# A change to a kernel

A Trainium2 kernel in Tile. Each change is traced through the code before it is run; then its result is given, and at the end why.

## The inputs

From the reference program:

~~~python
D_MODEL = 1024
BATCH = 1
SEQ = 1024
DEPTH = 1
POOL_WINDOWS = (2, 4, 8, 16)
N_POOL_GROUPS = len(POOL_WINDOWS)
POOL_GROUP_DIM = D_MODEL // 8
POOL_W = N_POOL_GROUPS * POOL_GROUP_DIM
FOX_HEADS = 8
FOX_HEAD_DIM = 64
FOX_W = FOX_HEADS * FOX_HEAD_DIM
Q_BLOCK = 128
OFF_POOL = 0
OFF_Q = OFF_POOL + POOL_W
OFF_K = OFF_Q + FOX_W
OFF_V = OFF_K + FOX_W
OFF_F = OFF_V + FOX_W
OFF_GP = OFF_F + FOX_HEADS
OFF_GF = OFF_GP + D_MODEL
IN_W = OFF_GF + D_MODEL
N_MEM = 256
X_HEADS = 4
X_HEAD_DIM = 128
X_W = X_HEADS * X_HEAD_DIM
D_FF = 2816
CONV_WIDTH = 3
RMS_EPS = 1e-6
kernel_name = "hybrid_pool_fox_memxattn_convffn"
_drawn_inputs = setup_inputs
def setup_inputs(seed: int = 0) -> dict:
    key = jax.random.key(seed)
    ks = jax.random.split(key, 32)
    L, D = DEPTH, D_MODEL
    f32 = jnp.float32
    def nrm(k, shape, fan_in):
        return jax.random.normal(k, shape, f32) * (fan_in ** -0.5)
    def gain(k):
        return 1.0 + 0.05 * jax.random.normal(k, (L, D), f32)
    b_forget = (jnp.linspace(1.0, 5.0, FOX_HEADS, dtype=f32)[None, :]
                + 0.1 * jax.random.normal(ks[5], (L, FOX_HEADS), f32))
    return {
        "x": jax.random.normal(ks[0], (BATCH, SEQ, D), f32),
        "mem": jax.random.normal(ks[1], (BATCH, N_MEM, D), f32),
        "mix_pre_g": gain(ks[2]),
        "mix_post_g": gain(ks[3]),
        "w_in": nrm(ks[4], (L, D, IN_W), D),
        "b_forget": b_forget,
        "pool_w": nrm(ks[6], (L, N_POOL_GROUPS, POOL_GROUP_DIM, POOL_GROUP_DIM), POOL_GROUP_DIM),
        "pool_scale": 1.0 + 0.1 * jax.random.normal(ks[7], (L, POOL_W), f32),
        "w_pool_br": nrm(ks[8], (L, POOL_W, D), POOL_W),
        "w_fox_br": nrm(ks[9], (L, FOX_W, D), FOX_W),
        "w_mix_out": nrm(ks[10], (L, D, D), D),
        "xa_pre_g": gain(ks[11]),
        "xa_post_g": gain(ks[12]),
        "mem_g": gain(ks[13]),
        "w_xq": nrm(ks[14], (L, D, X_W), D),
        "w_xkv": nrm(ks[15], (L, D, 2 * X_W), D),
        "w_xo": nrm(ks[16], (L, X_W, D), X_W),
        "ffn_pre_g": gain(ks[17]),
        "ffn_post_g": gain(ks[18]),
        "w_up": nrm(ks[19], (L, D, 2 * D_FF), D),
        "conv_w": nrm(ks[20], (L, CONV_WIDTH, 2 * D_FF), CONV_WIDTH),
        "conv_b": 0.01 * jax.random.normal(ks[21], (L, 2 * D_FF), f32),
        "w_down": nrm(ks[22], (L, D_FF, D), D_FF),
    }
def setup_inputs(seed=0):
    import zlib
    import numpy as np
    out = dict(_drawn_inputs(seed))
    spreads = {}
    factors = {'conv_b': 7.643}
    for name, (base, spread) in spreads.items():
        noise = np.random.default_rng([zlib.crc32(name.encode()), seed]).standard_normal(out[name].shape)
        drawn = base * np.exp(spread * noise) if base else spread * noise
        out[name] = __import__('jax').numpy.asarray(drawn.astype(out[name].dtype))
    for name, factor in factors.items():
        out[name] = (out[name] * factor).astype(out[name].dtype)
    return out
~~~

## The kernel

This version passes the check below.

~~~python
import math
from contextlib import ExitStack
import concourse.bass as bass
import concourse.tile as tile
from concourse import mybir
from concourse.masks import make_identity
from concourse._compat import with_exitstack
F32 = mybir.dt.float32
F32R = mybir.dt.float32r
BF16 = mybir.dt.bfloat16
AF = mybir.ActivationFunctionType
ALU = mybir.AluOpType
AX = mybir.AxisListType
P = 128
S = 1024
D = 1024
M = 256
NH = 8
DH = 64
XH = 4
FF = 2816
NJ = FF // P
KT = D // P
NT = S // P
EPS = 1e-6
NEG = -1e30
WINDOWS = (2, 4, 8, 16)
VF = 4 * DH + NH
@with_exitstack
def hybrid_kernel(ctx, tc, out, x, mem, gains, b_forget, w_fm, w_v0, w_v1, pool_w, pool_scale,
                  w_pool_br, w_fox_br, w_mix_out, w_xq, w_xk, w_xv, w_xo, w_up, conv_w, conv_b,
                  w_down):
    nc = tc.nc
    const = ctx.enter_context(tc.tile_pool(name="const", bufs=1))
    sm = ctx.enter_context(tc.tile_pool(name="sm", bufs=16))
    hp = ctx.enter_context(tc.tile_pool(name="hp", bufs=4))
    wp = ctx.enter_context(tc.tile_pool(name="wp", bufs=2))
    ap = ctx.enter_context(tc.tile_pool(name="ap", bufs=28))
    ps = ctx.enter_context(tc.tile_pool(name="ps", bufs=4, space=bass.MemoryType.PSUM))
    dram = ctx.enter_context(tc.tile_pool(name="dram", bufs=1, space=bass.MemoryType.DRAM))
    mix_post_g, mix_pre_g, xa_pre_g, xa_post_g, mem_g, ffn_pre_g, ffn_post_g = (
        gains[k] for k in ("mix_post", "mix_pre", "xa_pre", "xa_post", "mem", "ffn_pre", "ffn_post"))
    uid = [0]
    def nm(s):
        uid[0] += 1
        return f"{s}_{uid[0]}"
    def slot(shape=(P, 1024), dt=F32, s="a"):
        return ap.tile(list(shape), dt, tag="A", name=nm(s))
    def hslot(s="h"):
        return hp.tile([P, KT, 512], F32R, tag="H", name=nm(s))
    def small(cols=1, s="s"):
        return sm.tile([P, cols], F32, tag=f"s{cols}", name=nm(s))
    wide = [ps.tile([P, 1024], F32, tag=f"w{i}", name=f"wide{i}", bufs=1) for i in range(2)]
    banks = [ps.tile([P, 512], F32, tag=f"b{i}", name=f"bank{i}", bufs=1) for i in range(4)]
    rings = {}
    def ring(**kinds):
        rings.clear()
        for k, ids in kinds.items():
            rings[k] = [list(ids), 0]
    def bank(kind="q"):
        r = rings[kind]
        r[1] += 1
        return banks[r[0][(r[1] - 1) % len(r[0])]]
    wcount = [0]
    def wbank():
        wcount[0] += 1
        return wide[(wcount[0] - 1) % 2]
    def halves(w):
        return [w[:, :512], w[:, 512:]]
    ring(q=(0, 1, 2, 3))
    def f32(a):
        return a.bitcast(F32)
    def split(hi, lo, src):
        nc.scalar.activation(hi, src, AF.Copy)
        nc.vector.tensor_tensor(lo, src, f32(hi), ALU.subtract)
    def column_halves(k2, n):
        return w_mix_out[k2][:, :, n * 512:(n + 1) * 512]
    stream = [w_fm[4 + h] for h in range(NH)] + [w_fm[i] for i in (3, 2, 1, 0)]
    for first, br in ((12, w_pool_br), (20, w_fox_br)):
        for m in range(8):
            stream += [w_fm[first + m], br[m]]
    for half in range(2):
        stream += [column_halves(k2, n) for n in range(2) for k2 in range(4)]
    stream += [w_xk[i] for i in range(XH)] + [w_xv[i] for i in range(4)] + [w_xq[i] for i in range(XH)]
    for j in range(NJ):
        stream += [w_up[j], w_up[NJ + j]]
    stream += [w_down[j * P:(j + 1) * P, :] for n in (NJ, NJ - 4) for j in range(n)]
    issued, taken = [], [0]
    def issue():
        src = stream[len(issued)]
        cols = 1
        for d in src.shape[1:]:
            cols *= d
        raw = wp.tile([P, 1024], F32, tag="wr", name=nm("wr"))
        hi = wp.tile([P, 1024], F32R, tag="wh", name=nm("wh"))
        lo = wp.tile([P, 1024], F32R, tag="wl", name=nm("wl"))
        dst = raw[:, :cols]
        if len(src.shape) == 3:
            dst = dst.rearrange("p (k n) -> p k n", k=src.shape[1])
        nc.sync.dma_start(out=dst, in_=src)
        split(hi[:, :cols], lo[:, :cols], raw[:, :cols])
        issued.append((hi, lo))
    def wload():
        while len(issued) < min(taken[0] + 2, len(stream)):
            issue()
        taken[0] += 1
        return issued[taken[0] - 1]
    def mm3(o, lh, ll, rh, rl, start, stop):
        nc.tensor.matmul(o, lh, rh, start=start, stop=False)
        nc.tensor.matmul(o, lh, rl, start=False, stop=False)
        nc.tensor.matmul(o, ll, rh, start=False, stop=stop)
    ident = const.tile([P, P], F32, name="ident")
    make_identity(nc, ident)
    identb = const.tile([P, P], BF16, name="identb")
    nc.vector.tensor_copy(identb, ident)
    maskb = const.tile([P, P], BF16, name="maskb")
    nc.gpsimd.memset(maskb, 0.0)
    nc.gpsimd.affine_select(out=maskb, in_=maskb, compare_op=ALU.is_ge, fill=NEG, base=0,
                            pattern=[[-1, P]], channel_multiplier=1)
    mhalf = const.tile([P, 1], F32, name="mhalf")
    nc.gpsimd.memset(mhalf, -0.5)
    rcnt = const.tile([P, 16], F32, name="rcnt")
    for t in range(16):
        nc.gpsimd.memset(rcnt[:, t:t + 1], 1.0 / (t + 1))
    zf = const.tile([P, NT, NH], F32, name="zf")
    def gain_tile(g, eng=None):
        t = slot(s="g")
        (eng or nc.sync).dma_start(out=t, in_=g.partition_broadcast(P))
        return t
    def rstd_of(ss):
        ms = small()
        nc.gpsimd.tensor_scalar(ms, ss, 1.0 / D, EPS, ALU.mult, ALU.add)
        r = small()
        nc.gpsimd.tensor_tensor(r, ms, mhalf, ALU.pow)
        return r
    def norm_to(h, src, g):
        ss = small()
        nc.scalar.activation(h, src, AF.Square, accum_out=ss)
        r = rstd_of(ss)
        nc.vector.scalar_tensor_tensor(h, src, r, g, ALU.mult, ALU.mult)
    def transpose_pair(pair, dst, cols):
        for k2 in range(KT // 2):
            b = bank("q").rearrange("p (k t) -> p k t", k=2)
            for kk in range(2):
                for t in range(2):
                    nc.tensor.transpose(b[:, kk, t * P:(t + 1) * P],
                                        pair[t][:, (2 * k2 + kk) * P:(2 * k2 + kk + 1) * P], ident)
            hi, lo = dst(k2)
            split(hi, lo, b)
    def feature_major(w, hT, o, halves=(0, 1), nk=KT, off=0):
        wh, wl = w
        for k in range(nk):
            ks = slice((off + k) * P, (off + k + 1) * P)
            st, sp = k == 0, k == nk - 1
            for h in halves:
                nc.tensor.matmul(o[h], wh[:, ks], hT[h][0][:, k], start=st, stop=False)
            for h in halves:
                nc.tensor.matmul(o[h], wh[:, ks], hT[h][1][:, k], start=False, stop=False)
            for h in halves:
                nc.tensor.matmul(o[h], wl[:, ks], hT[h][0][:, k], start=False, stop=sp)
    h1 = [(hslot(), hslot()) for _ in range(2)]
    xr = [slot(s="x") for _ in range(3)]
    nc.sync.dma_start(out=xr[0], in_=x[:P, :])
    g = gain_tile(mix_pre_g, nc.scalar)
    nc.sync.dma_start(out=xr[1], in_=x[P:2 * P, :])
    hr = [slot(s="hn") for _ in range(4)]
    wv = [(slot(dt=F32R, s="wvh"), slot(dt=F32R, s="wvl")) for _ in range(4)]
    vt = [[slot((P, 2, 4, P), F32R, s="v") for _ in range(4)] for _ in range(2)]
    def load_wv(src, n):
        raws = [slot(s="wvr") for c in range(4)]
        for c in range(4):
            nc.sync.dma_start(out=raws[c][:, :2 * n], in_=src[c])
        for c in range(4):
            raw = raws[c]
            split(wv[c][0][:, :2 * n], wv[c][1][:, :2 * n], raw[:, :2 * n])
    def v_tile(t, half, n):
        hh, tt = h1[t // 4], slice((t % 4) * P, (t % 4 + 1) * P)
        o = wbank()
        for k in range(KT):
            wh, wl = (w[:, (k % 2) * n:(k % 2 + 1) * n] for w in wv[k // 2])
            mm3(o[:, :n], hh[0][:, k, tt], hh[1][:, k, tt], wh, wl, k == 0, k == KT - 1)
        ov = o[:, :256].rearrange("p (h d) -> p h d", d=DH)
        v = vt[half][t // 2][:, t % 2]
        split(v[:, :, :DH], v[:, :, DH:], ov)
        if half == 0:
            nc.vector.tensor_add(zf[:, t], o[:, 256:256 + NH], bf_bc)
    bf_bc = const.tile([P, NH], F32, name="bf_bc")
    nc.gpsimd.dma_start(out=bf_bc, in_=b_forget.partition_broadcast(P))
    psc = const.tile([P, 4], F32, name="psc")
    nc.gpsimd.dma_start(out=psc, in_=pool_scale)
    cwt = const.tile([P, 3, 2 * NJ], F32, name="cwt")
    nc.gpsimd.dma_start(out=cwt, in_=conv_w)
    cbt = const.tile([P, 2 * NJ], F32, name="cbt")
    nc.gpsimd.dma_start(out=cbt, in_=conv_b)
    for t in range(NT):
        xt, h = xr[t % 3], hr[t % 4]
        if t > 1:
            nc.sync.dma_start(out=xt, in_=x[t * P:(t + 1) * P, :])
        norm_to(h, xt, g)
        if t == 1:
            load_wv(w_v0, VF)
        if t % 2:
            half, c0 = t // 4, (t % 4 - 1) * P
            transpose_pair((hr[(t - 1) % 4], h),
                           lambda k2: tuple(h1[half][j][:, 2 * k2:2 * k2 + 2, c0:c0 + 256] for j in range(2)),
                           None)
            v_tile(t - 1, 0, VF)
            v_tile(t, 0, VF)
    def tiny(s):
        return sm.tile([P, NT * NH], F32, tag="tiny", name=nm(s), bufs=5)
    zz = zf.rearrange("p t h -> p (t h)")
    e_, s_, q_, d_, s2_ = (tiny(t) for t in ("e", "s", "q", "d", "s2"))
    m_ = e_
    nc.vector.scalar_tensor_tensor(d_, zz, -1.0, zz, ALU.mult, ALU.max)
    nc.scalar.activation(e_, d_, AF.Exp, scale=-1.0)
    nc.vector.tensor_scalar(d_, e_, 2.0, None, ALU.add)
    nc.vector.reciprocal(d_, d_)
    nc.vector.tensor_tensor(s_, e_, d_, ALU.mult)
    nc.vector.tensor_tensor(s2_, s_, s_, ALU.mult)
    nc.vector.tensor_scalar(q_, s2_, 1.0 / 17, None, ALU.mult)
    for k in range(7, 0, -1):
        nc.vector.scalar_tensor_tensor(q_, q_, 1.0 / (2 * k + 1), s2_, ALU.add, ALU.mult)
    nc.vector.scalar_tensor_tensor(q_, q_, 1.0, s_, ALU.add, ALU.mult)
    nc.vector.tensor_scalar(m_, zz, 0.0, None, ALU.min)
    lf = d_
    nc.vector.scalar_tensor_tensor(lf, q_, -2.0, m_, ALU.mult, ALU.add)
    lfv = lf.rearrange("p (t h) -> p t h", h=NH)
    cs = slot((P, S), F32R, s="cs")
    ct = slot((NH, S), F32, s="ct")
    qk = slot((P, 2, 512), F32R, s="qk")
    qksc = const.tile([P, 1], F32, name="qksc")
    nc.gpsimd.memset(qksc[:DH], DH ** -0.5)
    nc.gpsimd.memset(qksc[DH:], 1.0)
    on8 = slot((NH, 512), F32, s="on8")
    nc.gpsimd.memset(on8, 1.0)
    for hf in range(2):
        b = bank("q")
        for t in range(4):
            nc.tensor.transpose(b[:NH, t * P:(t + 1) * P], lfv[:, hf * 4 + t], ident)
        nc.vector.tensor_tensor_scan(ct[:, hf * 512:(hf + 1) * 512], on8, b[:NH], 0.0 if hf == 0 else ct[:, 511:512],
                                     ALU.mult, ALU.add)
    nc.vector.tensor_copy(cs[0:NH], ct)
    nc.vector.tensor_tensor(cs[32:32 + NH], ct, f32(cs[0:NH]), ALU.subtract)
    nc.vector.tensor_scalar(cs[64:64 + NH], f32(cs[0:NH]), -1.0, None, ALU.mult)
    nc.vector.tensor_scalar(cs[96:96 + NH], f32(cs[32:32 + NH]), -1.0, None, ALU.mult)
    load_wv(w_v1, 256)
    for t in range(NT):
        v_tile(t, 1, 256)
    qs = [slot((P, S), F32R, s="qs") for _ in range(2)]
    qe = [slot((P, S), F32R, s="qe") for _ in range(2)]
    kd = [slot((P, S), F32R, s="kd") for _ in range(2)]
    ke = [slot((P, S), F32R, s="ke") for _ in range(2)]
    pr = [slot(s="pr") for _ in range(2)]
    ptr = [[slot((P, 4, 256), F32R, s="pt") for _ in range(2)] for _ in range(3)]
    pcount, ptcount = [0], [0]
    o_raw = [None] * 4
    for j in range(2):
        nc.gpsimd.memset(f32(qe[j][DH:DH + 4]), 1.0)
        nc.gpsimd.memset(f32(ke[j][DH:DH + 4]), 1.0)
    ring(t=(0, 1), m=(2,), j=(3,))
    LEAD = 6
    def project(h):
        j = h % 2
        wh, wl = wload()
        for hf in range(2):
            c = slice(hf * 512, (hf + 1) * 512)
            b = bank("j")
            for k in range(KT):
                ks = slice(k * P, (k + 1) * P)
                mm3(b, wh[:, ks], wl[:, ks], h1[hf][0][:, k], h1[hf][1][:, k], k == 0, k == KT - 1)
                if k < KT - 1:
                    yield
            if hf == 0:
                nc.sync.dma_start(out=f32(qe[j][DH + 2:DH + 3]), in_=f32(cs[h:h + 1]))
                nc.sync.dma_start(out=f32(qe[j][DH + 3:DH + 4]), in_=f32(cs[32 + h:33 + h]))
                nc.sync.dma_start(out=f32(ke[j][DH:DH + 1]), in_=f32(cs[64 + h:65 + h]))
                nc.sync.dma_start(out=f32(ke[j][DH + 1:DH + 2]), in_=f32(cs[96 + h:97 + h]))
            qkh, qkl = qk[:, 0, :], qk[:, 1, :]
            nc.scalar.activation(qkh, b, AF.Copy, scale=qksc)
            nc.vector.scalar_tensor_tensor(qkl, b, qksc, f32(qkh), ALU.mult, ALU.subtract)
            for dst, src in ((qs[j][:DH, c], qkh[:DH]), (kd[j][:DH, c], qkh[DH:]), (qs[j][DH:, c], qkl[:DH]),
                             (kd[j][DH:, c], qkh[DH:]), (qe[j][:DH, c], qkh[:DH]), (ke[j][:DH, c], qkl[DH:])):
                nc.sync.dma_start(out=f32(dst), in_=f32(src))
            yield
    def softmax_rows(h, i, sums):
        j = h % 2
        n = (i + 1) * P
        qt = slice(i * P, (i + 1) * P)
        b = wbank()
        for c0 in range(0, n, 512):
            w = max(min(n - c0, 512), 256)
            bo = b[:, c0:c0 + w]
            nc.tensor.matmul(bo, qs[j][:, qt], kd[j][:, c0:c0 + w], start=True, stop=False)
            last = c0 + w >= n
            nc.tensor.matmul(bo, qe[j][:DH + 4, qt], ke[j][:DH + 4, c0:c0 + w], start=False, stop=not last)
            if last:
                nc.tensor.matmul(b[:, n - P:n], identb, maskb, start=False, stop=True)
        mx = small()
        nc.vector.tensor_reduce(mx, b[:, :n], AX.X, ALU.max, negate=True)
        pt = pr[pcount[0] % len(pr)]
        pcount[0] += 1
        nc.scalar.activation(pt[:, :n], b[:, :n], AF.Exp, bias=mx, accum_out=sums)
        return pt
    rd = dram.tile([NH // 2, 2, S], F32, name="rd")
    def normalise(hp_, sums):
        r = sm.tile([P, 2 * NT], F32, tag="rs", name=nm("rs"), bufs=2)
        nc.vector.reciprocal(r, sums.rearrange("p a t -> p (a t)"))
        b = bank("m")
        nc.tensor.transpose(b[:2 * NT, :P], r, ident)
        rt = sm.tile([2 * NT, P], F32, tag="rt", name=nm("rt"), bufs=1)
        nc.vector.tensor_copy(rt, b[:2 * NT, :P])
        nc.sync.dma_start(out=rd[hp_].rearrange("a (t p) -> (a t) p", p=P), in_=rt)
        rb = slot(s="rb")
        for a in range(2):
            nc.sync.dma_start(out=rb[a * DH:(a + 1) * DH], in_=rd[hp_, a].partition_broadcast(DH))
        nc.vector.tensor_mul(o_raw[hp_], o_raw[hp_], rb)
    def step(gen, n):
        for _ in range(n):
            next(gen, None)
    step(project(0), 99)
    us = {}
    def pool_inputs(gi):
        wh, wl = wload()
        us[gi] = slot(s="u")
        for hf in range(2):
            c = slice(hf * 512, (hf + 1) * 512)
            b = bank("j")
            for k in range(KT):
                ks = slice(k * P, (k + 1) * P)
                mm3(b, wh[:, ks], wl[:, ks], h1[hf][0][:, k], h1[hf][1][:, k], k == 0, k == KT - 1)
                if k < KT - 1:
                    yield
            nc.scalar.activation(us[gi][:, c], b, AF.Copy)
            yield
    fill = [project(h) for h in range(1, NH)] + [pool_inputs(3), pool_inputs(2)]
    filler = (u for f in fill for u in f)
    step(filler, LEAD)
    for h in range(NH):
        if h % 2 == 0:
            o_raw[h // 2] = slot(s="o")
            sums = sm.tile([P, 2, NT], F32, tag="sums", name=nm("sums"), bufs=2)
        for c in range(4):
            ng = c // 2 + 1
            pts = []
            for _ in range(ng):
                pts.append(ptr[ptcount[0] % 3])
                ptcount[0] += 1
            for j in range(2):
                nc.gpsimd.memset(f32(pts[-1][j][:, (2 * c + 1) % 4, :P]), 0.0)
            for i in (2 * c, 2 * c + 1):
                pt = softmax_rows(h, i, sums[:, h % 2, i:i + 1])
                step(filler, 2)
                qh = slice((i % 2) * P, (i % 2 + 1) * P)
                for g4 in range(ng):
                    ks = [k for k in range(4 * g4, 4 * g4 + 4) if k <= i]
                    b = bank("t").rearrange("p (k t) -> p k t", t=P)
                    for a, k in enumerate(ks):
                        nc.tensor.transpose(b[:, a], pt[:, k * P:(k + 1) * P], ident)
                    a = len(ks)
                    split(pts[g4][0][:, :a, qh], pts[g4][1][:, :a, qh], b[:, :a])
            o = bank("m")
            nk = 2 * c + 2
            for k in range(nk):
                v = vt[h // 4][k // 2][:, k % 2, h % 4]
                for j in range(2):
                    nc.tensor.matmul(o[:, :256], v, pts[k // 4][j][:, k % 4], start=k + j == 0,
                                     stop=k == nk - 1 and j == 1)
            dst = o_raw[h // 2][DH * (h % 2):DH * (h % 2) + DH, c * 256:(c + 1) * 256]
            t64 = sm.tile([DH, 256], F32, tag="t64", name=nm("t64"), bufs=2)
            nc.scalar.activation(t64, o[:DH, :256], AF.Copy)
            nc.vector.tensor_add(dst, t64, o[DH:, :256])
        if h % 2 == 1:
            normalise(h // 2, sums)
    ring(q=(0, 1), j=(2, 3))
    mixed = [(slot((P, S), F32R, s="mxh"), slot((P, S), F32R, s="mxl")) for _ in range(4)]
    pwh, pwl = (slot((P, 512), F32R, s="pw") for _ in range(2))
    pwr = slot(s="pwr")
    nc.sync.dma_start(out=pwr[:, :512], in_=pool_w)
    split(pwh, pwl, pwr[:, :512])
    def pooled(gi):
        win, u = WINDOWS[gi], us[gi]
        cur, sh = u, 1
        bufs = [slot(s="ws"), slot(s="ws")]
        lv = 0
        while sh < win:
            to = bufs[lv % 2]
            nc.vector.tensor_copy(to[:, :sh], cur[:, :sh])
            nc.vector.tensor_add(to[:, sh:], cur[:, sh:], cur[:, :S - sh])
            cur, sh, lv = to, sh * 2, lv + 1
        pld = bufs[lv % 2]
        nc.vector.scalar_tensor_tensor(pld[:, win - 1:], cur[:, win - 1:], 1.0 / win, u[:, win - 1:],
                                       ALU.mult, ALU.subtract)
        nc.vector.tensor_tensor(pld[:, :win - 1], cur[:, :win - 1], rcnt[:, :win - 1], ALU.mult)
        nc.vector.tensor_tensor(pld[:, :win - 1], pld[:, :win - 1], u[:, :win - 1], ALU.subtract)
        ph, pl = slot((P, S), F32R, s="ph"), slot((P, S), F32R, s="pl")
        split(ph, pl, pld)
        return ph, pl
    def mix_group(gi, pld):
        ph, pl = pld
        gs = slice(gi * P, (gi + 1) * P)
        for hf in range(2):
            c = slice(hf * 512, (hf + 1) * 512)
            b = bank()
            mm3(b, pwh[:, gs], pwl[:, gs], ph[:, c], pl[:, c], True, True)
            nc.scalar.activation(mixed[gi][0][:, c], b, AF.Copy, scale=psc[:, gi:gi + 1])
            nc.vector.scalar_tensor_tensor(mixed[gi][1][:, c], b, psc[:, gi:gi + 1], f32(mixed[gi][0][:, c]),
                                           ALU.mult, ALU.subtract)
    t1 = [slot(s="t1") for _ in range(8)]
    def gate():
        w = wload()
        og = wbank()
        feature_major(w, h1, halves(og))
        sg = slot(s="sg")
        nc.scalar.activation(sg, og, AF.Sigmoid)
        return sg
    def branch(m, sg, src, combine):
        br = wload()
        ob = [bank("q"), bank("q")]
        for k in range(4):
            ks = slice(k * P, (k + 1) * P)
            for hf in range(2):
                c = slice(hf * 512, (hf + 1) * 512)
                mm3(ob[hf], br[0][:, ks], br[1][:, ks], src[k][0][:, c], src[k][1][:, c], k == 0, k == 3)
        for hf in range(2):
            combine(m, slice(hf * 512, (hf + 1) * 512), sg, ob[hf])
    def put(m, c, sg, b):
        nc.vector.tensor_mul(t1[m][:, c], b, sg[:, c])
    def add(m, c, sg, b):
        nc.vector.tensor_mul(sg[:, c], b, sg[:, c])
        nc.vector.tensor_add(t1[m][:, c], t1[m][:, c], sg[:, c])
    step(filler, 99)
    pl3, pl2 = pooled(3), pooled(2)
    step(pool_inputs(1), 99)
    step(pool_inputs(0), 99)
    mix_group(3, pl3)
    pl1 = pooled(1)
    mix_group(2, pl2)
    pl0 = pooled(0)
    sg = gate()
    mix_group(1, pl1)
    mix_group(0, pl0)
    ring(q=(0, 1, 2, 3))
    for m in range(8):
        if m:
            sg = gate()
        branch(m, sg, mixed, put)
    ofox = []
    for j in range(4):
        hi, lo = slot((P, S), F32R, s="oh"), slot((P, S), F32R, s="ol")
        split(hi, lo, o_raw[j])
        ofox.append((hi, lo))
    for m in range(8):
        sg = gate()
        branch(m, sg, ofox, add)
        if m == 2:
            gm = gain_tile(mem_g)
            mT = [(slot((P, 4, M), F32R, s="mth"), slot((P, 4, M), F32R, s="mtl")) for _ in range(2)]
            mn = []
            for t in range(2):
                mt = slot(s="m")
                hm = slot(s="mn")
                nc.sync.dma_start(out=mt, in_=mem[t * P:(t + 1) * P, :])
                norm_to(hm, mt, gm)
                mn.append(hm)
        if m == 4:
            transpose_pair(mn, lambda k2: tuple(mT[k2 // 2][j][:, 2 * (k2 % 2):2 * (k2 % 2) + 2, :]
                                                for j in range(2)), None)
    x1d = dram.tile([S, D], F32, name="x1d")
    x2d = dram.tile([S, D], F32, name="x2d")
    def post_norm_add(yg, ss, xt):
        r = rstd_of(ss)
        nc.vector.scalar_tensor_tensor(xt, yg, r, xt, ALU.mult, ALU.add)
    def sum2(s2):
        s1 = small()
        nc.gpsimd.tensor_add(s1, s2[:, 0:1], s2[:, 1:2])
        return s1
    g_post, g_pre = gain_tile(mix_post_g), gain_tile(xa_pre_g)
    h2 = [(hslot(), hslot()) for _ in range(2)]
    msr = [slot((P, 2, 512), F32R, s="ms") for _ in range(2)]
    for half in range(2):
        c = slice(half * 512, (half + 1) * 512)
        ys = [slot(s="y") for _ in range(4)]
        s2s = [small(2, s="ss") for _ in range(4)]
        junk = slot((P, 512), s="junk")
        for n in range(2):
            acc = [h for w in wide for h in halves(w)] if n == 0 else banks
            for k2 in range(KT // 2):
                wh, wl = wload()
                for kk in range(2):
                    k = 2 * k2 + kk
                    msp = msr[k % 2]
                    split(msp[:, 0], msp[:, 1], t1[k][:, c])
                    ns = slice(kk * 512, (kk + 1) * 512)
                    for t in range(4):
                        tt = slice(t * P, (t + 1) * P)
                        mm3(acc[t], msp[:, 0, tt], msp[:, 1, tt], wh[:, ns], wl[:, ns], k == 0, k == KT - 1)
            for t in range(4):
                nc.scalar.activation(junk, acc[t], AF.Square, accum_out=s2s[t][:, n:n + 1])
                ns = slice(n * 512, (n + 1) * 512)
                nc.vector.tensor_mul(ys[t][:, ns], acc[t], g_post[:, ns])
        for t in range(4):
            tg = half * 4 + t
            xt = slot(s="xr")
            nc.sync.dma_start(out=xt, in_=x[tg * P:(tg + 1) * P, :])
            post_norm_add(ys[t], sum2(s2s[t]), xt)
            nc.sync.dma_start(out=x1d[tg * P:(tg + 1) * P, :], in_=xt)
            norm_to(ys[t], xt, g_pre)
            if t % 2:
                transpose_pair((ys[t - 1], ys[t]),
                               lambda k2: tuple(h2[half][j][:, 2 * k2:2 * k2 + 2, (t - 1) * P:(t + 1) * P]
                                                for j in range(2)), None)
    kx = [slot((P, XH, M), F32R, s="kx") for _ in range(2)]
    for h in range(XH):
        w = wload()
        b = wbank()
        for k in range(KT):
            ks = slice(k * P, (k + 1) * P)
            mh, ml = (mT[k // 4][j][:, k % 4] for j in range(2))
            mm3(b[:, :M], w[0][:, ks], w[1][:, ks], mh, ml, k == 0, k == KT - 1)
        split(kx[0][:, h], kx[1][:, h], b[:, :M])
    vx = [slot((P, 2, 512), F32R, s="vx") for _ in range(2)]
    acc = halves(wbank())
    for c in range(4):
        w = wload()
        for t in range(2):
            for kk in range(2):
                k = 2 * c + kk
                mh, ml = (mT[k // 4][j][:, k % 4, t * P:(t + 1) * P] for j in range(2))
                ns = slice(kk * 512, (kk + 1) * 512)
                mm3(acc[t], mh, ml, w[0][:, ns], w[1][:, ns], k == 0, k == KT - 1)
    for t in range(2):
        split(vx[0][:, t], vx[1][:, t], acc[t])
    scale = 1.0 / math.sqrt(P)
    xq = [[slot((P, 2, 512), F32R, s="xq") for _ in range(XH)] for _ in range(2)]
    def xquery(h):
        wh, wl = wload()
        o = halves(wbank())
        for k in range(KT):
            ks = slice(k * P, (k + 1) * P)
            for hf in range(2):
                mm3(o[hf], wh[:, ks], wl[:, ks], h2[hf][0][:, k], h2[hf][1][:, k], k == 0, k == KT - 1)
            if k < KT - 1:
                yield
        for hf in range(2):
            nc.scalar.activation(xq[hf][h][:, 0], o[hf], AF.Copy, scale=scale)
            nc.vector.scalar_tensor_tensor(xq[hf][h][:, 1], o[hf], scale, f32(xq[hf][h][:, 0]),
                                           ALU.mult, ALU.subtract)
        yield
    step(xquery(0), 99)
    step(xquery(1), 99)
    filler = (u for h in (2, 3) for u in xquery(h))
    woh, wol = hslot("woh"), hslot("wol")
    wohv, wolv = (w.rearrange("p k n -> p (k n)").rearrange("p (k n) -> p k n", k=4) for w in (woh, wol))
    def load_wo():
        for k in range(4):
            raw = wp.tile([P, 1024], F32, tag="wr", name=nm("wr"))
            nc.sync.dma_start(out=raw, in_=w_xo[k * P:(k + 1) * P, :])
            split(wohv[:, k], wolv[:, k], raw)
    h3 = [(hslot(), hslot()) for _ in range(2)]
    pxr = [slot((P, 2, 2, M), s="px") for _ in range(2)]
    pxn = [0]
    ring(s=(0, 1), t=(2,), a=(3,), q=(0, 1))
    def xscores(pair, t):
        half, tt = t // 4, slice((t % 4) * P, (t % 4 + 1) * P)
        px = pxr[pxn[0] // 2 % 2][:, pxn[0] % 2]
        pxn[0] += 1
        mx, sums, r = small(2), small(2), small(2)
        b = bank("s").rearrange("p (h m) -> p h m", h=2)
        for a in range(2):
            h = 2 * pair + a
            mm3(b[:, a], xq[half][h][:, 0, tt], xq[half][h][:, 1, tt], kx[0][:, h], kx[1][:, h], True, True)
        nc.vector.tensor_reduce(mx, b, AX.X, ALU.max, negate=True)
        for a in range(2):
            nc.scalar.activation(px[:, a], b[:, a], AF.Exp, bias=mx[:, a:a + 1], accum_out=sums[:, a:a + 1])
        nc.vector.reciprocal(r, sums)
        for a in range(2):
            nc.vector.tensor_scalar(px[:, a], px[:, a], r[:, a:a + 1], None, ALU.mult)
        return px
    def xtranspose(t, px, pT):
        qc = slice((t % 2) * P, (t % 2 + 1) * P)
        b = bank("t").rearrange("p (h m t) -> p h m t", h=2, m=2)
        for a in range(2):
            for mt in range(2):
                nc.tensor.transpose(b[:, a, mt], px[:, a, mt * P:(mt + 1) * P], ident)
        for a in range(2):
            split(pT[a][:, 0, :, qc], pT[a][:, 1, :, qc], b[:, a])
    def xvalues(pair, pT):
        ox = slot((P, 2, 2, 256), F32R, s="ox")
        for a in range(2):
            h = 2 * pair + a
            b = bank("a")[:, :256]
            hs = slice(h * P, (h + 1) * P)
            for mt in range(2):
                mm3(b, vx[0][:, mt, hs], vx[1][:, mt, hs], pT[a][:, 0, mt], pT[a][:, 1, mt], mt == 0, mt == 1)
            split(ox[:, a, 0], ox[:, a, 1], b)
        return ox
    def new_pT():
        return [slot((P, 2, 2, 256), F32R, s="pT") for _ in range(2)]
    pT0 = []
    for t in range(NT):
        px = xscores(0, t)
        step(filler, 2)
        if t % 2 == 0:
            pT0.append(new_pT())
        xtranspose(t, px, pT0[-1])
        if t == 3:
            load_wo()
    g_post, g_pre = gain_tile(xa_post_g), gain_tile(ffn_pre_g)
    junk = slot(s="junk")
    def xout(q4, ox):
        yr = []
        for t in range(2):
            tt = slice(t * P, (t + 1) * P)
            tg = 2 * q4 + t
            xt = slot(s="xr")
            nc.sync.dma_start(out=xt, in_=x1d[tg * P:(tg + 1) * P, :])
            y = slot(s="y")
            yr.append(y)
            b = wbank()
            for k in range(XH):
                for n in range(2):
                    ns = slice(n * 512, (n + 1) * 512)
                    o = ox[k // 2][:, k % 2]
                    mm3(b[:, ns], o[:, 0, tt], o[:, 1, tt], wohv[:, k, ns], wolv[:, k, ns], k == 0, k == 3)
            ss = small()
            nc.scalar.activation(junk, b, AF.Square, accum_out=ss)
            nc.vector.tensor_mul(y, b, g_post)
            post_norm_add(y, ss, xt)
            nc.sync.dma_start(out=x2d[tg * P:(tg + 1) * P, :], in_=xt)
            norm_to(y, xt, g_pre)
        return yr
    def xtrans(q4, yr):
        c0 = (q4 % 2) * 256
        transpose_pair(yr, lambda k2: tuple(h3[q4 // 2][j][:, 2 * k2:2 * k2 + 2, c0:c0 + 256] for j in range(2)), None)
    yrs = []
    pxs = [xscores(1, t) for t in (0, 1)]
    ox0 = [xvalues(0, pT0[0])]
    pT1 = new_pT()
    for t in (0, 1):
        xtranspose(t, pxs[t], pT1)
    for q4 in range(4):
        if q4 < 3:
            pxs = [xscores(1, 2 * q4 + 2 + t) for t in (0, 1)]
            ox0.append(xvalues(0, pT0[q4 + 1]))
        ox1 = xvalues(1, pT1)
        yrs.append(xout(q4, (ox0[q4], ox1)))
        if q4 < 3:
            pT1 = new_pT()
            for t in (0, 1):
                xtranspose(t, pxs[t], pT1)
        if q4 in (1, 2):
            xtrans(q4 - 1, yrs[q4 - 1])
    act = [slot(s="act") for _ in range(NJ)]
    cg = [slot(s="cg") for _ in range(2)]
    ring(q=(0, 1), u=(2, 3, 0, 1))
    def conv(dst, o, m, hf, zt):
        w0, w1, w2 = (cwt[:, i, m:m + 1] for i in range(3))
        b, d = o[hf], dst[:, hf * 512:(hf + 1) * 512]
        nc.scalar.activation(d, b, AF.Identity, bias=cbt[:, m:m + 1], scale=w2)
        nc.vector.scalar_tensor_tensor(d[:, 1:], b[:, :511], w1, d[:, 1:], ALU.mult, ALU.add)
        nc.vector.scalar_tensor_tensor(d[:, 2:], b[:, :510], w0, d[:, 2:], ALU.mult, ALU.add)
        if hf == 0:
            nc.vector.tensor_copy(zt, b[:, 510:512])
        else:
            nc.vector.scalar_tensor_tensor(d[:, 0:1], zt[:, 1:2], w1, d[:, 0:1], ALU.mult, ALU.add)
            nc.vector.scalar_tensor_tensor(d[:, 0:2], zt, w0, d[:, 0:2], ALU.mult, ALU.add)
    def conv_wide(dst, b, m):
        w0, w1, w2 = (cwt[:, i, m:m + 1] for i in range(3))
        nc.scalar.activation(dst, b, AF.Identity, bias=cbt[:, m:m + 1], scale=w2)
        nc.vector.scalar_tensor_tensor(dst[:, 1:], b[:, :S - 1], w1, dst[:, 1:], ALU.mult, ALU.add)
        nc.vector.scalar_tensor_tensor(dst[:, 2:], b[:, :S - 2], w0, dst[:, 2:], ALU.mult, ALU.add)
    for j in range(NJ):
        gt, ut = cg[j % 2], act[j]
        wg = wload()
        wu = wload()
        og = wbank()
        ou = [bank("u"), bank("u")]
        zt = small(2, s="zt")
        if j == 0:
            for hf in range(2):
                feature_major(wg, h3, halves(og), (hf,))
                feature_major(wu, h3, ou, (hf,))
                if hf == 0:
                    xtrans(2, yrs[2])
                    xtrans(3, yrs[3])
                conv(ut, ou, NJ + j, hf, zt)
            conv_wide(gt, og, j)
        else:
            feature_major(wg, h3, halves(og))
            conv_wide(gt, og, j)
            feature_major(wu, h3, ou)
            for hf in range(2):
                conv(ut, ou, NJ + j, hf, zt)
        nc.scalar.activation(gt, gt, AF.Gelu_apprx_tanh)
        nc.vector.tensor_mul(ut, ut, gt)
    g_post = gain_tile(ffn_post_g)
    junk = slot((P, 512), s="junk")
    asr = [slot((P, 2, 512), F32R, s="as") for _ in range(2)]
    LAST = 4
    wdl = [hslot("wd") for _ in range(2)]
    wdv = [w.rearrange("p k n -> p (k n)").rearrange("p (k n) -> p k n", k=LAST) for w in wdl]
    for half in range(2):
        c = slice(half * 512, (half + 1) * 512)
        acc = [halves(wide[0]), halves(wide[1]), banks[2:], banks[:2]]
        nk = NJ if half == 0 else NJ - LAST
        for j in range(nk):
            w = wload()
            sp = asr[j % 2]
            split(sp[:, 0], sp[:, 1], act[j][:, c])
            for t in range(4):
                tt = slice(t * P, (t + 1) * P)
                for n in range(2):
                    ns = slice(n * 512, (n + 1) * 512)
                    mm3(acc[t][n], sp[:, 0, tt], sp[:, 1, tt], w[0][:, ns], w[1][:, ns], j == 0, j == NJ - 1)
        sps = []
        if half == 1:
            for j in range(nk, NJ):
                raw = wp.tile([P, 1024], F32, tag="wr", name=nm("wr"))
                nc.sync.dma_start(out=raw, in_=w_down[j * P:(j + 1) * P, :])
                split(wdv[0][:, j - nk], wdv[1][:, j - nk], raw)
                sp = slot((P, 2, 512), F32R, s="asl")
                split(sp[:, 0], sp[:, 1], act[j][:, c])
                sps.append(sp)
        ys, s2s = [slot(s="y") for _ in range(4)], [small(2, s="ss") for _ in range(4)]
        for t in range(4):
            tt = slice(t * P, (t + 1) * P)
            for n in range(2):
                ns = slice(n * 512, (n + 1) * 512)
                for i, sp in enumerate(sps):
                    mm3(acc[t][n], sp[:, 0, tt], sp[:, 1, tt], wdv[0][:, i, ns], wdv[1][:, i, ns],
                        False, i == LAST - 1)
                nc.scalar.activation(junk, acc[t][n], AF.Square, accum_out=s2s[t][:, n:n + 1])
                nc.vector.tensor_mul(ys[t][:, ns], acc[t][n], g_post[:, ns])
        for t in range(4):
            tg = half * 4 + t
            xt = slot(s="xr")
            nc.sync.dma_start(out=xt, in_=x2d[tg * P:(tg + 1) * P, :])
            post_norm_add(ys[t], sum2(s2s[t]), xt)
            nc.sync.dma_start(out=out[tg * P:(tg + 1) * P, :], in_=xt)
def _chunks(w, cols):
    import numpy as np
    K = w.shape[0]
    w = w.reshape(K // P, P, w.shape[1] // P, P).transpose(2, 1, 0, 3)
    return np.ascontiguousarray(w.reshape(w.shape[0], P, K))
def kernel(**inputs):
    import numpy as np
    import concourse.bacc as bacc
    from concourse.bass_utils import run_bass_kernel_spmd
    a = {k: np.asarray(v) for k, v in inputs.items()}
    w_in = a["w_in"][0]
    order = list(range(512))
    for h in range(NH):
        order += list(range(512 + h * DH, 512 + (h + 1) * DH))
        order += list(range(1024 + h * DH, 1024 + (h + 1) * DH))
    order += list(range(2056, 4104))
    w_fm = _chunks(w_in[:, order], P)
    def rows2(w):
        n = w.shape[1]
        return np.ascontiguousarray(w.reshape(4, 2, P, n).transpose(0, 2, 1, 3).reshape(4, P, 2 * n))
    v0 = list(range(1536, 1792)) + list(range(2048, 2056))
    arrays = {
        "x": a["x"][0], "mem": a["mem"][0], "b_forget": a["b_forget"],
        "w_fm": w_fm, "w_v0": rows2(w_in[:, v0]), "w_v1": rows2(w_in[:, 1792:2048]),
        "pool_w": a["pool_w"][0].transpose(1, 0, 2).reshape(P, 512),
        "pool_scale": a["pool_scale"][0].reshape(4, P).T,
        "w_pool_br": _chunks(a["w_pool_br"][0], P), "w_fox_br": _chunks(a["w_fox_br"][0], P),
        "w_mix_out": a["w_mix_out"][0].reshape(4, 2, P, D).transpose(0, 2, 1, 3),
        "w_xq": _chunks(a["w_xq"][0], P),
        "w_xk": _chunks(a["w_xkv"][0][:, :512], P),
        "w_xv": rows2(a["w_xkv"][0][:, 512:]),
        "w_xo": a["w_xo"][0],
        "w_up": _chunks(a["w_up"][0], P),
        "conv_w": a["conv_w"][0].reshape(3, 2 * NJ, P).transpose(2, 0, 1),
        "conv_b": a["conv_b"][0].reshape(2 * NJ, P).T,
        "w_down": a["w_down"][0],
    }
    gnames = ("mix_pre", "mix_post", "xa_pre", "xa_post", "mem", "ffn_pre", "ffn_post")
    for n in gnames:
        arrays["g_" + n] = a[n + "_g"]
    nc = bacc.Bacc("TRN2", target_bir_lowering=False, num_devices=1)
    feeds, args = {}, {}
    for n, v in arrays.items():
        v = np.ascontiguousarray(v)
        feeds["in_" + n] = v
        args[n] = nc.dram_tensor("in_" + n, v.shape, F32, kind="ExternalInput").ap()
    out = nc.dram_tensor("out", (S, D), F32, kind="ExternalOutput").ap()
    gains = {n: args.pop("g_" + n) for n in gnames}
    for n in gnames:
        gains[n] = gains[n].rearrange("a d -> (a d)")
    args["b_forget"] = args["b_forget"].rearrange("a d -> (a d)")
    with tile.TileContext(nc) as tc:
        hybrid_kernel(tc, out, gains=gains, **args)
    r = run_bass_kernel_spmd(nc, [feeds], core_ids=[0])
    return r.results[0]["out"].reshape(1, S, D)
~~~

## The check

Each version is built for the chip and then run in the instruction-level simulator with its race detector on. The run must end, and the outputs must be finite and agree with the reference within bounds. A version can fail by a data race, a semaphore race, a deadlock, NaN or inf, wrong values, a read of memory that it has not written, or a refusal by the build. The simulator fills memory that was never written with NaN and refuses most reads of bytes that still belong to an earlier tile. Tile gives a tile its slot at its first write; tiles of one tag take their slots in the order in which the code first writes them, while other ready work may be reordered; a deadlock over slots is found when the kernel is built.

## Change 1, to the kernel above

~~~diff
--- before.py
+++ after.py
@@ -86,6 +86,8 @@
         stream += [w_up[j], w_up[NJ + j]]
     stream += [w_down[j * P:(j + 1) * P, :] for n in (NJ, NJ - 4) for j in range(n)]
     issued, taken = [], [0]
+    def in_order(dma):
+        tc.keep_in_program_order(dma)
     def issue():
         src = stream[len(issued)]
         cols = 1
@@ -97,7 +99,9 @@
         dst = raw[:, :cols]
         if len(src.shape) == 3:
             dst = dst.rearrange("p (k n) -> p k n", k=src.shape[1])
-        nc.sync.dma_start(out=dst, in_=src)
+        dma = nc.sync.dma_start(out=dst, in_=src)
+        if len(issued) < 2:
+            in_order(dma)
         split(hi[:, :cols], lo[:, :cols], raw[:, :cols])
         issued.append((hi, lo))
     def wload():
@@ -160,16 +164,17 @@
                 nc.tensor.matmul(o[h], wl[:, ks], hT[h][0][:, k], start=False, stop=sp)
     h1 = [(hslot(), hslot()) for _ in range(2)]
     xr = [slot(s="x") for _ in range(3)]
-    nc.sync.dma_start(out=xr[0], in_=x[:P, :])
-    g = gain_tile(mix_pre_g, nc.scalar)
-    nc.sync.dma_start(out=xr[1], in_=x[P:2 * P, :])
+    in_order(nc.sync.dma_start(out=xr[0], in_=x[:P, :]))
+    g = slot(s="g")
+    in_order(nc.sync.dma_start(out=g, in_=mix_pre_g.partition_broadcast(P)))
+    in_order(nc.sync.dma_start(out=xr[1], in_=x[P:2 * P, :]))
     hr = [slot(s="hn") for _ in range(4)]
     wv = [(slot(dt=F32R, s="wvh"), slot(dt=F32R, s="wvl")) for _ in range(4)]
     vt = [[slot((P, 2, 4, P), F32R, s="v") for _ in range(4)] for _ in range(2)]
     def load_wv(src, n):
         raws = [slot(s="wvr") for c in range(4)]
         for c in range(4):
-            nc.sync.dma_start(out=raws[c][:, :2 * n], in_=src[c])
+            in_order(nc.sync.dma_start(out=raws[c][:, :2 * n], in_=src[c]))
         for c in range(4):
             raw = raws[c]
             split(wv[c][0][:, :2 * n], wv[c][1][:, :2 * n], raw[:, :2 * n])
@@ -195,7 +200,7 @@
     for t in range(NT):
         xt, h = xr[t % 3], hr[t % 4]
         if t > 1:
-            nc.sync.dma_start(out=xt, in_=x[t * P:(t + 1) * P, :])
+            in_order(nc.sync.dma_start(out=xt, in_=x[t * P:(t + 1) * P, :]))
         norm_to(h, xt, g)
         if t == 1:
             load_wv(w_v0, VF)
@@ -206,6 +211,7 @@
                            None)
             v_tile(t - 1, 0, VF)
             v_tile(t, 0, VF)
+    load_wv(w_v1, 256)
     def tiny(s):
         return sm.tile([P, NT * NH], F32, tag="tiny", name=nm(s), bufs=5)
     zz = zf.rearrange("p t h -> p (t h)")
@@ -243,7 +249,6 @@
     nc.vector.tensor_tensor(cs[32:32 + NH], ct, f32(cs[0:NH]), ALU.subtract)
     nc.vector.tensor_scalar(cs[64:64 + NH], f32(cs[0:NH]), -1.0, None, ALU.mult)
     nc.vector.tensor_scalar(cs[96:96 + NH], f32(cs[32:32 + NH]), -1.0, None, ALU.mult)
-    load_wv(w_v1, 256)
     for t in range(NT):
         v_tile(t, 1, 256)
     qs = [slot((P, S), F32R, s="qs") for _ in range(2)]
@@ -722,6 +727,9 @@
                 split(sp[:, 0], sp[:, 1], act[j][:, c])
                 sps.append(sp)
         ys, s2s = [slot(s="y") for _ in range(4)], [small(2, s="ss") for _ in range(4)]
+        xts = [slot(s="xr") for _ in range(4)]
+        for t in range(4):
+            nc.sync.dma_start(out=xts[t], in_=x2d[(half * 4 + t) * P:(half * 4 + t + 1) * P, :])
         for t in range(4):
             tt = slice(t * P, (t + 1) * P)
             for n in range(2):
@@ -732,9 +740,7 @@
                 nc.scalar.activation(junk, acc[t][n], AF.Square, accum_out=s2s[t][:, n:n + 1])
                 nc.vector.tensor_mul(ys[t][:, ns], acc[t][n], g_post[:, ns])
         for t in range(4):
-            tg = half * 4 + t
-            xt = slot(s="xr")
-            nc.sync.dma_start(out=xt, in_=x2d[tg * P:(tg + 1) * P, :])
+            tg, xt = half * 4 + t, xts[t]
             post_norm_add(ys[t], sum2(s2s[t]), xt)
             nc.sync.dma_start(out=out[tg * P:(tg + 1) * P, :], in_=xt)
 def _chunks(w, cols):
~~~

### Trace

1. Hunks in order.
 - `in_order(dma)` is defined; it calls `tc.keep_in_program_order(dma)`.
 - `issue()` keeps its DMA's handle and passes it to `in_order` for the first two weight tiles (tag `wr`).
 - The loads of `xr[0]`, `g`, `xr[1]` are wrapped. `g` now comes from `slot(s="g")` and moves from the scalar queue to the sync queue.
 - The four DMAs of `load_wv` and the `xt` loads for t>1 are wrapped.
 - `load_wv(w_v1, 256)` moves from after the `cs` writes to right after the first `v_tile` loop. This touches tag `A` (4 `wvr` tiles) and the `wv` tiles.
 - The tail allocates four `xts` on tag `A`, and their DMAs from `x2d` now precede the Square/mul loop. The old per-t `xt` allocation is gone.

2. The helper. `tc.keep_in_program_order` is a scheduling request on the traced DMA; its body is not printed, and the verdict cannot rest on it. The chained order is x0, g, x1, four `w_v0`, x2..x7, four `w_v1`, then the first two weights. Could that chain close a cycle? x3 overwrites `xr[0]` and waits for `norm_to` at t=0, which needs only x0 and g, both ahead of it. x7 overwrites `xr[1]` and waits for t=4, which needs x4. Each wait points backward, so the chain itself is consistent.

3. `g` on the sync queue. It is the same `partition_broadcast(P)` source into a `[128,1024]` F32 tile with no cast, and a plain load may issue from SP. Its first reader is `norm_to(h, xt, g)`, and the write is traced earlier. No fault here.

4. The moved `load_wv(w_v1)`. Question: do its raws find slots? First writes on tag `A` so far: `xr` 3, `g` 1, `hr` 4, first `wvr` 4, `wv` 8, `vt[0]` 4, total 24. Four new raws make 28, equal to `bufs=28` even if nothing was released. The `split` into `wv` overwrites tiles that `v_tile(t, 0, VF)` still reads; those matmuls are traced before it, so a write-after-read edge holds it back. After them `on8`, `ct`, `qk`, `cs` and `vt[1]` need slots, and the first raws, `xr`, `g` and `hr` have no later accessors, so they return. `v_tile(t, 1, 256)` reads columns up to 512 of each `wv` tile, and `2 * n` is 512. This hunk closes.

5. The first two weights. `issue()` is first reached from `step(project(0), 99)`, after `load_wv(w_v1)`. The two `wr` tiles have two slots and no earlier user. Nothing after the pair is chained, so no later slot wait is dragged in.

6. The tail: which `A` tiles are alive when half 0 ends? `act` has `NJ` = 2816/128 = 22 tiles. Each is read by `split(sp[:, 0], sp[:, 1], act[j][:, c])` in both halves (the last four through `asl` in half 1), so no act is released before its half-1 split. `cg` has no accessor after the up-projection loop. `g_post` (1) and `asr` (2) are written and live. That is 22 + 1 + 2 = 25, leaving 3 slots. `wdl` is on tag `H` and does not count. `junk` is first written by the Square, so it is not yet placed.

7. How does the earlier arrangement live with that? First writes there run `junk`, `ys[0]`, `ys[1]` (28 in use), then `ys[2]` and `ys[3]` need two more. Half 1's split for j=0 writes `asr[0]`, last read by half 0's j=20 matmuls, and the split for j=1 writes `asr[1]`, last read by j=21. Neither needs a new accumulator write, so both can run early, and `act[0]` and `act[1]` are released. `ys[2]` and `ys[3]` fit exactly. All eight accumulators are then drained, half 1 proceeds, more acts return, and each `xt` gets a slot. The arrangement had no spare slot at this point.

8. The new order of first writes after the 25 is `xts[0]`, `xts[1]`, `xts[2]`, `xts[3]`, `junk`, `ys[0]`. The DMAs take the 3 free slots for `xts[0..2]`. The two early splits release `act[0]` and `act[1]`, which go to `xts[3]` and `junk`. Usage is now 20 acts + `g_post` + 2 `asr` + 4 `xts` + `junk` = 28.

9. Who can free a slot for `ys[0]`?
 - An `xts[t]` is released after `post_norm_add(ys[t], ...)` and the store to `out`, which need `ys[t]`.
 - `junk` serves Squares through t=3 and both halves.
 - `g_post` is read by the muls of both halves.
 - `asr` is in use until the j loop of half 1 ends.
 - The next act is `act[2]`, whose half-1 split writes `asr[0]` again and must follow half 1's j=0 matmuls.

10. Can those j=0 matmuls run? They cover t=0..3 and n=0..1, and with `start` true at j=0 they overwrite `acc[0][0]`, which is `wide[0]`. That must follow half 0's `nc.vector.tensor_mul(ys[t][:, ns], acc[t][n], g_post[:, ns])` at t=0. That mul is the first write of `ys[0]` and needs a slot. The cycle is closed: `ys[0]` slot, `act[2]` release, split j=2, `asr[0]` free, j=0 matmuls, `wide[0]` drained, `ys[0]` write.

11. Could reordering escape it? Tiles of one tag take slots in code order of first write, so `ys[0]` cannot pass the `xts`. Even a full use of the two early releases gives 5 slots for `xts` (4) plus `junk` (1). The other acts 3..17 sit behind the same `asr` reuse, and the `asl` tiles of the last four are first written after `ys[0]`. No schedule supplies a sixth slot.

12. Rest of the tail: `xts` data comes from `x2d` rows stored by `xout` with the same indices, so the values would be right if the slots existed. The early hunks show no fault on the printed lines. The fault in steps 8 to 11 is certain on every schedule and arises while slots are assigned, so the forecast is a slot deadlock found at build, before any simulation.

Verdict before the run: it deadlocks (chance of passing: 4 in 100).

### Result

The version deadlocked.

~~~text
DeadlockException: Deadlock detected!
Tile wh_1022_10534 (needed by I-10537, InstActivation from kernel.py::74) is waiting for a slot of tag 'wh' of pool 'wp' (bufs=2); all of that tag's slots are held by wh_1019_10502, wh_992_10406.
Tile y_994_10437 (needed by I-10454, InstTensorTensor from kernel.py::741) is waiting for a slot of tag 'A' of pool 'ap' (bufs=28); all of that tag's slots are held by act_746_6950, act_747_6951, act_748_6952, act_749_6953, act_750_6954, act_751_6955, act_752_6956, act_753_6957, act_754_6958, act_755_6959, act_756_6960, act_757_6961, act_758_6962, act_759_6963, act_760_6964, act_761_6965, act_762_6966, act_763_6967, act_764_6968, act_765_6969, as_924_9729, as_925_9730, g_922_9726, junk_923_9728, xr_1002_10445, xr_1003_10446, xr_1004_10447, xr_1005_10448.
Tile wr_1027_10597 (needed by I-10600, InstDMACopy from kernel.py::102) is waiting for a slot of tag 'wr' of pool 'wp' (bufs=2); all of that tag's slots are held by wr_1021_10533, wr_1024_10565.
If the tiles on a line above must be live at the same time, raise bufs= for their tag or give some of them another tag.
  line 797, in kernel: with tile.TileContext(nc) as tc:
~~~

## Trying a fix

Steps 8 to 10 found this fault: y_994 waits on tag 'A' (28 slots), four held by xr_1002 to xr_1005. The wh_1022 and wr_1027 waits likely follow. A repair must hold the early rows outside 'A'; tag 'H' has two slots spare beside wdl.

~~~diff
--- before.py
+++ after.py
@@ -728,5 +728,6 @@
                 sps.append(sp)
         ys, s2s = [slot(s="y") for _ in range(4)], [small(2, s="ss") for _ in range(4)]
-        xts = [slot(s="xr") for _ in range(4)]
+        xrows = hp.tile([P, 4, D], F32, tag="H", name=nm("xr"))
+        xts = [xrows[:, t] for t in range(4)]
         for t in range(4):
             nc.sync.dma_start(out=xts[t], in_=x2d[(half * 4 + t) * P:(half * 4 + t + 1) * P, :])
~~~

One `H` tile holds 4 x 1024 F32, the size of its slot. Over both halves, two such tiles and two `wdl` tiles fill the four slots once `h3` is released. Tag `A` returns to `junk` plus four `ys`, exactly the 28 that fit before. The remaining risk is a fault in the chained early loads or the moved `load_wv`, hidden because simulation never began; their dependencies look complete. Chance of passing: 88 in 100.

The patched version passed the check.

The pass confirms that the patched version builds and runs within bounds in the simulator; it was not run on a chip. The patch cures the fault for the check and keeps the early loads of both halves. It gives up separate release: four rows share one `H` slot until the last is stored. Loading half 0's rows after its drain on tag `A` would also break the cycle. The try's "must" is too wide: half 1's early rows can stay on tag `A`, because in half 1 the splits release every `act` tile without waiting for a `ys` tile of that half. The chained loads and the moved `load_wv` were not tested alone.

## Why change 1 failed

The deciding rule, that one tag's slots go out in the order of first writes, is among the stated rules of Tile. Before the change `junk` and the four `ys` came ahead of every tail `xt`, so the three free slots and the two early `act` releases sufficed to drain all eight accumulators. Only then did an `xt` need a slot, when half 1 could release more `act` tiles.

On a chip. The build stops while the instructions are being ordered, so no program exists and nothing reaches a chip.

The trace in hindsight. Steps 6 and 8 to 10 decided it, and they hold: the count of 25 occupied slots, the five that can still be given out, and the first `ys` caught behind its own drain. The trace left out the `wh` and `wr` waits, which are likely consequences. Step 2 left the body of `tc.keep_in_program_order` open; the patched version keeps those calls and the moved `load_wv(w_v1, 256)`, so under this check neither is a fault there.

To carry over. When a load is hoisted so that its tiles are first written earlier within a nearly full tag, count the slots in the new order of first writes, and check whether the next release depends on a tile that now queues behind the hoisted ones.
